# A change to a kernel

A Trainium2 kernel in Tile. Each change is traced through the code before it is run; then its result is given, and at the end why.

## The inputs

From the reference program:

~~~python
D_MODEL = 1024
BATCH = 1
SEQ = 512
DEPTH = 1
CHUNK = 64
SSD_EXPAND = 2
SSD_INNER = SSD_EXPAND * D_MODEL
SSD_HEADDIM = 64
SSD_HEADS = SSD_INNER // SSD_HEADDIM
SSD_GROUPS = 4
SSD_STATE = 128
SSD_CONV = 4
SSD_XBC = SSD_INNER + 2 * SSD_GROUPS * SSD_STATE
SSD_CHUNK = CHUNK
ATT_HEADS = 16
ATT_HEADDIM = 64
ATT_LATENT = 256
IDX_HEADS = 8
IDX_HEADDIM = 64
TOPK_MAX = 256
Q_BLOCK = 128
REL_BUCKETS = 32
REL_MAX_DIST = 128
D_FF = 2816
FFN_CONV = 3
DN_ALPHA = (2.0 * DEPTH) ** 0.25
DN_BETA = (8.0 * DEPTH) ** -0.25
LN_EPS = 1e-5
kernel_name = "hybrid_ssd_dsa_gated_deepnorm_block"
~~~

The reference program's inputs, by name, type and shape:

~~~text
x: float32 [1, 512, 1024]
ln_in_g: float32 [1024]
ln_in_b: float32 [1024]
w_in: float32 [1, 1024, 9064]
ssd_conv_w: float32 [1, 4, 3072]
ssd_conv_b: float32 [1, 3072]
ssd_dt_bias: float32 [1, 32]
ssd_A_log: float32 [1, 32]
ssd_D: float32 [1, 32]
ssd_norm_g: float32 [1, 2048]
att_kv_norm_g: float32 [1, 256]
att_w_uk: float32 [1, 16, 256, 64]
att_w_uv: float32 [1, 16, 256, 64]
idx_k_norm_g: float32 [1, 64]
idx_k_norm_b: float32 [1, 64]
rel_bias: float32 [32, 16]
w_br_ssd: float32 [1, 2048, 1024]
w_br_att: float32 [1, 1024, 1024]
w_out: float32 [1, 1024, 1024]
ln1_g: float32 [1, 1024]
ln1_b: float32 [1, 1024]
ffn_w_up: float32 [1, 1024, 5632]
ffn_conv_w: float32 [1, 3, 5632]
ffn_conv_b: float32 [1, 5632]
ffn_w_down: float32 [1, 2816, 1024]
ln2_g: float32 [1, 1024]
ln2_b: float32 [1, 1024]
~~~

## The kernel

This version passes the check below. Parts that the changes do not touch are left out, as marked.

~~~python
import itertools
import math
import numpy as np
import concourse.bass as bass
from concourse import mybir
from concourse._compat import with_exitstack
F32 = mybir.dt.float32
F32R = mybir.dt.float32r
AF = mybir.ActivationFunctionType
OP = mybir.AluOpType
PSUM = bass.MemoryType.PSUM
DRAM = bass.MemoryType.DRAM
P = 128
T = 512
NT = T // P
D = 1024
KD = D // P
NG = 4
NH = 32
FF = 2816
KF = FF // P
AH = 16
NP = AH // 2
EPS = 1e-5
ALPHA = 2.0 ** 0.25
BIG = 1e30
TOPK = 128
UW = 384
ATT_GATES = 2
SSD_GATES = 2
UNITS_A = [n / 18 for n in (0, 1, 1, 4, 2)]
UNITS_B = [n / 18 for n in (1, 2, 2, 5)]
PAD = 72
NOSYNC = mybir.DependencyInfo(mybir.DependencyClass.NoSync, mybir.DependencyReason.DATA)
VECS = [("ln_in_g", KD), ("ln_in_b", KD), ("kv_g", 2), ("conv_w", 96), ("conv_b", 24), ("norm_g", 16),
        ("ln1_g", KD), ("ln1_b", KD), ("ffn_w", 132), ("ffn_b", 44)]
ROWS = [("dt_bias", NH), ("A_log", NH), ("idx_g", 64), ("idx_b", 64), ("D", NH)]
def _offsets(parts):
    o, out = 0, {}
    for name, n in parts:
        out[name] = slice(o, o + n)
        o += n
    return out, o
def bcast(ap, n, parts=P):
    return bass.AP(tensor=ap.tensor, offset=ap.offset, ap=[[0, parts], [1, n]])
def tok(i):
    return slice(i * P, (i + 1) * P)
def half_of2(h):
    return slice(h * D, (h + 1) * D)
def half_of(h):
    return slice(h * T, (h + 1) * T)
@with_exitstack
def block_kernel(ctx, tc, A, out):
    nc = tc.nc
    E = ctx.enter_context
    cst = E(tc.tile_pool(name="cst", bufs=1))
    sml = E(tc.tile_pool(name="sml", bufs=2))
    wrw = E(tc.tile_pool(name="wrw", bufs=4))
    whl = E(tc.tile_pool(name="whl", bufs=3))
    dram = E(tc.tile_pool(name="dram", bufs=1, space=DRAM))
    ps_ = E(tc.tile_pool(name="ps", bufs=1, space=PSUM))
    pad = E(tc.tile_pool(name="pad", bufs=1, side="right"))
    pad.tile([P, PAD], F32, name="pad")
    wk = E(tc.tile_pool(name="wk", bufs=1, side="right"))
    BUFS = {"k4": 2, "g4": 2, "xs": 8, "v": 6, "y8": 2, "m2": 11, "xd": 4, "cv": 3, "e2": 2, "tn": 4, "to": 2, "kl": 2}
    def wt(tag, shape, name, dtype=F32):
        return wk.tile(shape, dtype, name=name, tag=tag, bufs=BUFS[tag])
    spread = ["m2", "m2", "xd", "m2", "cv", "m2", "m2", "xd", "m2", "cv", "m2", "xd", "m2", "cv", "m2", "xd"]
    spr = [0]
    def w16(name):
        spr[0] += 1
        return wt(spread[spr[0] % 16], [P, T], name, F32R)
    def ct(shape, name, dtype=F32):
        return cst.tile(shape, dtype, name=name, tag=name)
    def st(shape, name):
        return sml.tile(shape, F32, name=name, tag=name)
    def ps(tag, bufs=1):
        return ps_.tile([P, T], F32, name="p" + tag, tag=tag, bufs=bufs)
    def acc_tile():
        return ps("acc", 3)
    def tr_tile():
        return ps("tr", 2)
    rot = [0]
    def any_tile(tags):
        rot[0] += 1
        return ps(tags[rot[0] % len(tags)])
    def v3(t, n=NT, m=P):
        return t[:, :n * m].rearrange("p (a b) -> p a b", a=n)
    def flat(t):
        return t.rearrange("p a b -> p (a b)")
    xt = []
    for i in range(NT):
        t = wt("k4" if i < 2 else "g4", [P, D], "x")
        nc.sync.dma_start(t, A["x"][tok(i)])
        xt.append(t)
    raws = [wrw.tile([P, D], F32, name="wraw", tag="wraw") for _ in range(4)]
# ... lines 97 to 124 left out
    def rsqrt_small(src, scale, eps, n, i=0):
        v = st([P, n], f"rs_v{n}_{i}")
        nc.vector.tensor_scalar(v, src, scale, eps, OP.mult, OP.add)
        y = st([P, n], f"rs_y{n}_{i}")
        last_pow[0] = nc.gpsimd.tensor_tensor(y, v, mhalf[:, :n], OP.pow)
        return y
    def split(hi, lo, src):
        nc.scalar.activation(hi, src, AF.Copy)
        return nc.vector.tensor_tensor(lo, src, hi.bitcast(F32), OP.subtract)
    def wload(src, ahead=400, dst=None):
        cols = src.shape[1]
        with tc.high_priority(offset=ahead):
            raw = wrw.tile([P, D], F32, name="wraw", tag="wraw")
            last_w[0] = nc.sync.dma_start(raw[:, :cols], src)
            if dst is None:
                hi = whl.tile([P, D], F32R, name="whi", tag="whi")
                lo = whl.tile([P, D], F32R, name="wlo", tag="wlo")
            else:
                hi, lo = dst
            nc.scalar.activation(hi[:, :cols], raw[:, :cols], AF.Copy)
# ... lines 145 to 147 left out
    def w_halves(name, s):
        with tc.high_priority(offset=400):
            raw = wrw.tile([P, D], F32, name="wraw", tag="wraw")
            last_w[0] = nc.sync.dma_start(raw, A[name][s])
            w = [[w16("wh") for _ in range(2)] for _ in range(2)]
            for h in range(2):
                split(w[0][h], w[1][h], raw[:, half_of(h)])
        return w
    def w_(name, s, **kw):
        return wload(A[name][s], **kw)
    last_pe, chain = [None], [False]
    def pe(ins):
        if chain[0] and last_pe[0] is not None:
            tc.add_manual_dep(ins, last_pe[0].name, NOSYNC, reason="order")
        last_pe[0] = ins
    def mm(p, a, b, start, stop):
        pe(nc.tensor.matmul(p, a, b, start=start, stop=stop).ins)
    def mm_t(p, a, b):
        pe(nc.tensor.transpose(p, a, b).ins)
    def mm3(p, w, ws, r, first, last):
        mm(p, w[0][:, ws], r[0], start=first, stop=False)
        mm(p, w[1][:, ws], r[0], start=False, stop=False)
        mm(p, w[0][:, ws], r[1], start=False, stop=last)
    def proj(p, w, rhs, off=0, m=P, part=None):
        n = len(rhs)
        for k in range(*(part or (0, n))):
            mm3(p, w, slice(off + k * m, off + (k + 1) * m), rhs[k], k == 0, k == n - 1)
    def proj_h(w, p=None):
        p = p or acc_tile()
        proj(p, w, hT)
        return p
    def tok_mm(p, x, w, i, h, first, last):
        for j, (a, b) in enumerate(((0, 0), (1, 0), (0, 1))):
            nc.tensor.matmul(p, x[a][:, tok(i)], w[b][h], start=first and j == 0, stop=last and j == 2)
    def halves(w):
        return [[t[:, half_of(h)] for h in range(2)] for t in w]
    def ln_stats(src, i=0):
        s = st([P, 2, 6], "ln_st")
        for j in range(2):
            nc.vector.bn_stats(s[:, j], src[:, half_of(j)])
        mv = st([P, 2], f"ln_mv{i % 4}")
        nc.vector.bn_aggr(mv, s)
        return mv, rsqrt_small(mv[:, 1:2], 1.0, EPS, 1, i)
    def rms_root(sqs, n):
        s4 = ps("b")
        for i in range(NT):
            for j, sq in enumerate(sqs):
                mm(s4[:, i:i + 1], sq[:, tok(i)], ones[:, 0:1], start=j == 0, stop=j == len(sqs) - 1)
        return rsqrt_small(s4[:, :NT], 1.0 / n, EPS, NT)
    def rms_bcast(r):
        rb = ps("c")
        for i in range(NT):
            mm_t(rb[:, tok(i)], r[:, i:i + 1].to_broadcast([P, P]), ident)
        return rb
    def steps(p, w, rhs, off=0):
        for k in range(len(rhs)):
            proj(p, w, rhs, off=off, part=(k, k + 1))
            if k < len(rhs) - 1:
                yield
    def stack_parts(even, odd, p, scale, cols):
        for dst, b in ((even, 0), (odd, 64)):
            src = p[b:b + 64, cols]
            nc.scalar.activation(dst[b:b + 64], src, AF.Copy, scale=scale)
            nc.vector.scalar_tensor_tensor(dst[64 - b:P - b], src, scale, dst[b:b + 64].bitcast(F32),
                                           OP.mult, OP.subtract)
    htok_d = dram.tile([P, NT, D], F32, name="htok_d")
    ac_d = dram.tile([NH, T], F32, name="ac_d")
    ea_d = dram.tile([NH, T], F32, name="ea_d")
    rb_d = dram.tile([AH, UW], F32, name="rb_d")
    rs_d = dram.tile([AH, P, UW], F32, name="rs_d")
    ga_d = dram.tile([KD, P, T], F32, name="ga_d")
    ms_c = tc.tile_pool(name="mssd", bufs=1)
    mssd = ms_c.__enter__().tile([P, KD, T], F32, name="mssd")
    kp_c = tc.tile_pool(name="keep", bufs=1)
    kp = kp_c.__enter__()
    hhi = kp.tile([P, KD, T], F32R, name="hhi")
    hlo = kp.tile([P, KD, T], F32R, name="hlo")
    hT = [(hhi[:, k], hlo[:, k]) for k in range(KD)]
    maskt = [kp.tile([P, P * (i + 1)], F32, name=f"mask{i}", tag=f"mask{i}") for i in range(NT)]
    ckhi = kp.tile([P, 2, T], F32R, name="ckhi")
    cklo = kp.tile([P, 2, T], F32R, name="cklo")
    ckn = [(ckhi[:, k], cklo[:, k]) for k in range(2)]
    SH = [P, NT, NH]
    dt, dts, acT, cd = [kp.tile(SH, F32, name=n, tag=n) for n in ("dt", "dts", "acT", "cd")]
    m8 = kp.tile([P, 8], F32, name="m8")
    nc.scalar.activation(st([P, 1], "warm"), ones[:, :1], AF.Copy)
    line = {}
    def put(eng, i):
        if eng in line:
            tc.add_manual_dep(i.ins, line[eng].name, NOSYNC, reason="order")
        line[eng] = i.ins
        return i
    V, S, G = "vector", "scalar", "gpsimd"
    rss, mvs, nms = [], [], []
    for i, t in enumerate(xt):
        s = st([P, 2, 6], f"x_st{i}")
        for j in range(2):
# ... lines 245 to 248 left out
        if i < 3:
            put(G, nc.gpsimd.tensor_scalar(v, mv[:, 1:2], 1.0, EPS, OP.mult, OP.add))
        else:
            put(V, nc.vector.tensor_scalar(v, mv[:, 1:2], 1.0, EPS, OP.mult, OP.add))
        last_pow[0] = put(G, nc.gpsimd.tensor_tensor(y, v, mhalf[:, :1], OP.pow))
# ... lines 254 to 256 left out
    whls = [[whl.tile([P, D], F32R, name=n, tag=n) for n in ("whi", "wlo")] for _ in range(2)]
    y8s = [flat(wt("y8", [P, 4, T], "wq", F32R)) for _ in range(2)]
    wq = [whls[0]] + [[y[:, half_of2(j)] for y in y8s] for j in range(2)] + [whls[1]]
    def small(t, ks=slice(0, KD)):
        return t.rearrange("p (k m) -> p k m", m=P)[:, ks, :104]
    def w_hi(j, ks=slice(0, KD)):
        a, b = (small(t, ks) if j == 0 else t for t in (wq[j][0], raws[j]))
        put(S, nc.scalar.activation(a, b, AF.Copy))
    def w_lo(j):
        a, b, c = (small(t) if j == 0 else t for t in (wq[j][1], raws[j], wq[j][0]))
        put(V, nc.vector.tensor_tensor(a, b, c.bitcast(F32), OP.subtract))
    chain[0] = True
    trs = [acc_tile() for _ in range(3)] + [tr_tile() for _ in range(2)] + [ps(t) for t in "abc"]
    def warm(n):
        for _ in range(n):
            mm(trs[7][:, 3 * P:], ones, ones, start=True, stop=True)
    warm(20)
    for i, t in enumerate(xt):
        if i < 3:
            put(S, nc.scalar.activation(t, t, AF.Identity, bias=nms[i], scale=rss[i]))
        else:
            for j in range(2):
                x_ = t[:, half_of(j)]
# ... lines 280 to 286 left out
    def evict(k):
        hfs[k] = wt("v", [P, T], "hf")
        g_, b_ = vec["ln_in_g"][:, k:k + 1], vec["ln_in_b"][:, k:k + 1]
        if k in (1, 3, 5):
            put(S, nc.scalar.activation(hfs[k], trs[k], AF.Identity, bias=b_, scale=g_))
        else:
            put(V, nc.vector.tensor_scalar(hfs[k], trs[k], g_, b_, OP.mult, OP.add))
    def h_hi(k):
        put(S, nc.scalar.activation(hhi[:, k], hfs[k], AF.Copy))
    def h_lo(k):
        put(V, nc.vector.tensor_tensor(hlo[:, k], hfs[k], hhi[:, k].bitcast(F32), OP.subtract))
# ... lines 298 to 308 left out
    h_lo(2)
    evict(3)
    h_hi(3)
    evict(6)
    h_lo(3)
    w_hi(0, slice(4, KD))
    w_lo(0)
    h_hi(4)
    h_lo(4)
    w_hi(2)
    evict(5)
    evict(7)
    for k in (5, 6, 7):
        h_hi(k)
        h_lo(k)
    w_hi(3)
    for j in range(1, 4):
        w_lo(j)
    accs = [acc_tile() for _ in range(3)]
    hTq = [(a[:, P:], b[:, P:]) for a, b in hT]
    TQ = T - P
    first = [(accs[0][:104], wq[0], 104, hT), (accs[1][:, :TQ], wq[1], P, hTq), (accs[2][:, :TQ], wq[2], P, hTq)]
    def his(j, *ks):
        p, w, m, r = first[j]
        for k in ks:
            for x_ in r[k]:
                mm(p, w[0][:, k * P:k * P + m], x_, start=k == 0 and x_ is r[k][0], stop=False)
    def los(j, *ks):
        p, w, m, r = first[j]
        for k in ks:
            mm(p, w[1][:, k * P:k * P + m], r[k][0], start=False, stop=k == KD - 1)
    his(0, 0, 1)
    his(1, 0, 1)
    for k in (2, 3):
        his(0, k)
        his(1, k)
    los(0, 0, 1, 2, 3)
    his(0, 4)
    his(1, 4)
    his(2, 0, 1, 2)
    his(0, 5)
    his(1, 5)
    his(2, 3, 4, 5)
    for k in (6, 7):
        for j in range(3):
            his(j, k)
    los(0, 4, 5, 6, 7)
    los(1, *range(KD))
    los(2, *range(KD))
    chain[0] = False
    for b in range(2):
        hs = slice(b * 64, (b + 1) * 64)
        nc.vector.tensor_copy(Dv[hs], row["D"][hs].rearrange("p (q b) -> p b q", b=2)[:, b])
    smallT = wt("m2", [104, T], "smallT")
    nc.scalar.activation(smallT, accs[0][:104], AF.Copy)
    qis = [wt("y8", [P, 4, T - P], "qi", F32R) for _ in range(2)]
    qi = [qis[h // 4][:, h % 4] for h in range(8)]
    for j in range(2):
        stack_parts(qi[2 * j], qi[2 * j + 1], accs[1 + j], 1.0, slice(0, TQ))
    for j in range(2, 4):
        p = any_tile("abc")
        proj(p[:, :TQ], wq[3] if j == 2 else w_("w_qi", j), hTq)
        stack_parts(qi[2 * j], qi[2 * j + 1], p, 1.0, slice(0, TQ))
    smt = wt("xs", [P, NT, 104], "smt")
    tr = v3(tr_tile(), NT, 104)
    for i in range(NT):
        nc.tensor.transpose(tr[:, i], smallT[:, tok(i)], ident[:104, :104])
    nc.vector.tensor_copy(smt, tr)
    sp1 = wt("m2", [P, T], "sp1")
    wi = sp1[:, 160:192].rearrange("p (a b) -> p a b", a=NT)
    nc.vector.tensor_scalar(wi, smt[:, :, 96:104], 8.0 ** -0.5 * 64.0 ** -0.5, None, OP.mult)
    ikey = [None, None]
    def index_keys():
        mv4 = sp1[:, 192:200].rearrange("p (a b) -> p a b", a=NT)
        for i in range(NT):
            s = st([P, 6], "kst")
            nc.vector.bn_stats(s, smt[:, i, :64])
            nc.vector.bn_aggr(mv4[:, i], s)
        rs4 = rsqrt_small(mv4[:, :, 1], 1.0, EPS, NT)
        kn = wt("xs", [P, NT, 2, 64], "kn")
        for i in range(NT):
            nc.vector.tensor_scalar(kn[:, i, 0], smt[:, i, :64], mv4[:, i, 0:1], rs4[:, i:i + 1],
                                    OP.subtract, OP.mult)
        K4 = [P, NT, 64]
        nc.vector.tensor_tensor(kn[:, :, 0], kn[:, :, 0], row["idx_g"][:, None, :].to_broadcast(K4), OP.mult)
        nc.vector.tensor_tensor(kn[:, :, 1], kn[:, :, 0], row["idx_b"][:, None, :].to_broadcast(K4), OP.add)
        nc.vector.tensor_copy(kn[:, :, 0], kn[:, :, 1])
        khi, klo = [wt("xs", [P, T], n, F32R) for n in ("khi", "klo")]
        ikey[:] = khi, klo
        tr = tr_tile()
        for i in range(NT):
            nc.tensor.transpose(tr[:, tok(i)], kn[:, i].rearrange("p a b -> p (a b)"), ident)
        split(khi, klo, tr)
    def scores():
        khi, klo = ikey
        nc.vector.memset(maskt[0], 0.0)
        nc.vector.memset(maskt[0][:64, 64:], BIG)
        for i in range(1, NT):
            K = P * (i + 1)
            S = maskt[i]
            for h in range(8):
                p = tr_tile()
                mm(p[:, :K], qi[h][:, tok(i - 1)], khi[:, :K], start=True, stop=False)
                mm(p[:, :K], qi[h][:, tok(i - 1)], klo[:, :K], start=False, stop=True)
                r = wt("v", [P, T], "rel")
                nc.scalar.activation(r[:, :K], p[:, :K], AF.Relu)
                if h == 0:
                    nc.vector.tensor_scalar(S, r[:, :K], wi[:, i, 0:1], None, OP.mult)
                else:
                    nc.vector.scalar_tensor_tensor(S, r[:, :K], wi[:, i, h:h + 1], S, OP.mult, OP.add)
                if h == 7:
                    nc.vector.memset(S[:64, K - 64:], -3.0e38)
                yield
    def decays():
        dt4 = wt("m2", [P, 4, NT, NH], "dt4")
        u, e, s, s2 = [dt4[:, c] for c in range(4)]
        a = sp1[:, :NT * NH].rearrange("p (a b) -> p a b", a=NT)
        nc.vector.tensor_tensor(u, smt[:, :, 64:96], row["dt_bias"][:, None, :].to_broadcast(SH), OP.add)
        nc.vector.scalar_tensor_tensor(e, u, -1.0, u, OP.mult, OP.max)
        nc.scalar.activation(e, e, AF.Exp, scale=-1.0)
        nc.vector.tensor_scalar(s, e, 2.0, None, OP.add)
        nc.vector.reciprocal(s, s)
        nc.vector.tensor_tensor(s, s, e, OP.mult)
        nc.vector.tensor_tensor(s2, s, s, OP.mult)
        nc.vector.tensor_scalar(e, s2, 1.0 / 15.0, None, OP.mult)
        for c in (13, 11, 9, 7, 5, 3):
            nc.vector.scalar_tensor_tensor(e, e, 1.0 / c, s2, OP.add, OP.mult)
        nc.vector.scalar_tensor_tensor(e, e, 1.0, s, OP.add, OP.mult)
        nc.vector.tensor_scalar(u, u, 0.0, None, OP.max)
        nc.vector.scalar_tensor_tensor(dt, e, 2.0, u, OP.mult, OP.add)
        eA = sp1[:, 128:160]
        with tc.issue_after(last_pow[0].ins):
            nc.gpsimd.tensor_tensor(eA, e_t, row["A_log"], OP.pow)
        nc.vector.scalar_tensor_tensor(a, dt, -1.0, eA[:, None, :].to_broadcast(SH), OP.mult, OP.mult)
        ar = wt("m2", [NH, T], "ar")
        p = ps("c")
        for c in range(NT):
            nc.tensor.matmul(p[:NH, tok(c)], a[:, c], upper, start=True, stop=True)
        nc.scalar.activation(ar, p[:NH], AF.Copy)
        nc.sync.dma_start(ac_d, ar)
        ear = wt("m2", [NH, T], "ear")
        nc.scalar.activation(ear, ar, AF.Exp)
        nc.sync.dma_start(ea_d, ear)
        p = ps("c")
        for c in range(NT):
            nc.tensor.transpose(p[:, c * NH:(c + 1) * NH], ar[:, tok(c)], ident[:NH, :NH])
        nc.vector.tensor_copy(flat(acT), p[:, :NT * NH])
        p = ps("c")
        nc.tensor.matmul(p[:, :NT * NH], lastrow, flat(acT), start=True, stop=True)
        nc.scalar.activation(flat(cd), p[:, :NT * NH], AF.Exp)
        nc.vector.tensor_tensor(flat(u), p[:, :NT * NH], flat(acT), OP.subtract)
        nc.scalar.activation(u, u, AF.Exp)
        nc.vector.tensor_tensor(dts, dt, u, OP.mult)
    def latents():
        ck = [wt("xs", [P, T], "ck") for _ in range(2)]
        cks = [wt("m2", [P, T], "cks") for _ in range(2)]
        for j in range(2):
            p = proj_h(w_("w_ckv", j))
            nc.scalar.activation(ck[j], p, AF.Copy)
            nc.scalar.activation(cks[j], p, AF.Square)
        rb = rms_bcast(rms_root(cks, 256))
        for j in range(2):
            nc.vector.scalar_tensor_tensor(ck[j], ck[j], vec["kv_g"][:, j:j + 1], rb, OP.mult, OP.mult)
            split(ckhi[:, j], cklo[:, j], ck[j])
    def select(i, after):
        S = maskt[i]
        for r in range(TOPK // 8):
            if r == 0:
                with tc.issue_after(after.ins):
                    nc.vector.max(out=m8, in_=S)
            else:
                nc.vector.max(out=m8, in_=S)
            nc.vector.match_replace(out=S, in_to_replace=m8, in_values=S, imm_value=-3.4e38)
        nc.vector.tensor_scalar(S, S, -3.2e38, BIG, OP.is_ge, OP.mult)
    cwb = ct([P, 120], "cwb")
    nc.vector.tensor_scalar(cwb, pvec[:, voff["conv_w"].start:voff["conv_b"].stop], 0.5, None, OP.mult)
    ngh = ct([P, 16], "ngh")
    nc.vector.tensor_scalar(ngh, vec["norm_g"], 0.5, None, OP.mult)
    def conv_silu(dst, p, c):
        y = wt("cv", [P, T], "cv")
        nc.scalar.activation(y, p, AF.Identity, bias=cwb[:, 96 + c:97 + c], scale=cwb[:, 72 + c:73 + c])
        for k in (2, 1, 0):
            d = 3 - k
            nc.vector.scalar_tensor_tensor(y[:, d:], p[:, :T - d], cwb[:, 24 * k + c:24 * k + c + 1],
                                           y[:, d:], OP.mult, OP.add)
        nc.scalar.activation(dst, y, AF.Tanh)
        nc.vector.scalar_tensor_tensor(dst, dst, 1.0, y, OP.add, OP.mult)
    def in_b(g):
        bc = wt("k4", [P, 2, T], "bc")
        sins[g] = {"BT": bc[:, 0], "CT": bc[:, 1], "xs": [], "core": [], "v": []}
        p = acc_tile()
        yield from steps(p, w_("w_xbc", 16 + g), hT)
        conv_silu(bc[:, 0], p, 16 + g)
        yield
    def in_c(g):
        p = acc_tile()
        yield from steps(p, w_("w_xbc", 20 + g), hT)
        conv_silu(sins[g]["CT"], p, 20 + g)
        yield
    def in_x(g, j):
        p = acc_tile()
        yield from steps(p, w_("w_xbc", 4 * g + j), hT)
        xj = wt("xs", [P, T], "xs")
        conv_silu(xj, p, 4 * g + j)
        sins[g]["xs"].append(xj)
        yield
    def in_z(g, j):
        p = acc_tile()
        yield from steps(p, w_("w_z", 4 * g + j), hT)
        zs = wt("m2", [P, T], "zs")
        nc.scalar.activation(zs, p, AF.Tanh, scale=0.5)
        nc.vector.scalar_tensor_tensor(zs, zs, 1.0, p, OP.add, OP.mult)
        sins[g]["z", j] = zs
        ssd_gate(g, j)
        yield
    def out_br(g, s):
        w = w_("w_br_ssd", 4 * g + s)
        for j in range(2):
            n = 2 * s + j
            p = acc_tile()
            yield from steps(p, w, sins[g]["y"], off=T * j)
            if g == 0:
                nc.scalar.activation(mssd[:, n], p, AF.Copy)
            else:
                nc.vector.tensor_tensor(mssd[:, n], mssd[:, n], p, OP.add)
            yield
    def out_ga(n):
        p = acc_tile()
        yield from steps(p, w_("w_ga", n), hT)
        sg = wt("m2", [P, T], "sga")
        nc.scalar.activation(sg, p, AF.Tanh, scale=0.5)
        nc.sync.dma_start(ga_d[n], sg)
        yield
    def ssd_b(g):
        tr = v3(tr_tile())
        for c in range(NT):
            mm_t(tr[:, c], sins[g]["BT"][:, tok(c)], ident)
        bt = sins[g]["bt"] = wt("m2", [P, NT, P], "bt")
        nc.scalar.activation(bt, tr, AF.Copy)
    def ssd_cb(g):
        s_ = sins[g]
        tr = v3(tr_tile())
        for c in range(NT):
            mm(tr[:, c], s_["BT"][:, tok(c)], s_["CT"][:, tok(c)], start=True, stop=True)
        cbm = s_["cbm"] = wt("m2", [P, NT, P], "cbm")
        nc.vector.tensor_tensor(cbm, tr, upper[:, None, :].to_broadcast([P, NT, P]), OP.mult)
    def ssd_x(g, j):
        s_ = sins[g]
        x_ = s_["xs"][j]
        h0 = 2 * (4 * g + j)
        G = wt("g4", [P, 2, NT, P], "G")
        nc.sync.dma_start(G.rearrange("p a c l -> p a (c l)"),
                          bass.AP(tensor=ac_d.tensor, offset=ac_d.offset + h0 * T,
                                  ap=[[0, P], [T, 2], [1, T]]))
        eaB = wt("e2", [P, T], "eaB")
        for b in range(2):
            nc.sync.dma_start(eaB[b * 64:(b + 1) * 64], bcast(ea_d[h0 + b:h0 + b + 1, :], T, 64))
        tr = v3(tr_tile())
        for c in range(NT):
            mm_t(tr[:, c], x_[:, tok(c)], ident)
        X4, X3 = [P, NT, 2, 64], [P, NT - 1, 2, 64]
        xd = wt("xd", X4, "xd")
        xdd = wt("xd", X3, "xdd")
        tr4 = tr.rearrange("p c (h d) -> p c h d", h=2)
        hs2 = slice(h0, h0 + 2)
        nc.vector.tensor_tensor(xdd, tr4[:, :NT - 1], dts[:, :NT - 1, hs2, None].to_broadcast(X3), OP.mult)
        nc.vector.tensor_tensor(xd, tr4, dt[:, :, hs2, None].to_broadcast(X4), OP.mult)
        s_["core", j] = [xd, xdd, G, eaB, None]
    def ssd_g(g, j, n):
        G = sins[g]["core", j][2]
        h, c0 = n // 2, n % 2 * 2
        q = 2 * (4 * g + j) + h
        for c in range(c0, c0 + 2):
            nc.scalar.activation(G[:, h, c], G[:, h, c], AF.Relu, bias=acT[:, c, q:q + 1], scale=-1.0)
        if n == 3:
            nc.scalar.activation(G, G, AF.Exp, scale=-1.0)
    def ssd_gm(g, j):
        G = sins[g]["core", j][2]
        nc.vector.tensor_tensor(G, G, sins[g]["cbm"][:, None].to_broadcast([P, 2, NT, P]), OP.mult)
    def ssd_s(g, j, bank):
        s_ = sins[g]
        xd, xdd, G, eaB, _ = s_["core", j]
        h0 = 2 * (4 * g + j)
        sp = v3(ps(bank), NT - 1)
        for c in range(NT - 1):
            mm(sp[:, c], s_["bt"][:, c], xdd[:, c].rearrange("p h d -> p (h d)"), start=True, stop=True)
        pv = wt("m2", [P, NT - 1, P], "pv")
        nc.scalar.activation(pv[:, 0], sp[:, 0], AF.Copy)
        for c in range(1, NT - 1):
            for h in range(2):
                hs = slice(h * 64, (h + 1) * 64)
                nc.vector.scalar_tensor_tensor(pv[:, c, hs], pv[:, c - 1, hs],
                                               cd[:, c, h0 + h:h0 + h + 1], sp[:, c, hs],
                                               OP.mult, OP.add)
        s_["core", j][4] = pv
    def ssd_y(g, j):
        s_ = sins[g]
        xd, xdd, G, eaB, pv = s_["core", j]
        yo = ps("b")
        for c in range(1, NT):
            mm(yo[:, tok(c)], pv[:, c - 1], s_["CT"][:, tok(c)], start=True, stop=True)
        nc.vector.tensor_tensor(eaB[:, P:], yo[:, P:], eaB[:, P:], OP.mult)
    def ssd_d(g, js):
        s_ = sins[g]
        yds = [ps(t) for t in "ca"]
        for j, yd in zip(js, yds):
            xd, xdd, G, eaB, pv = s_["core", j]
            for c in range(NT):
                for h in range(2):
                    mm(yd[h * 64:(h + 1) * 64, tok(c)], xd[:, c, h], G[:, h, c], start=True, stop=True)
        for j, yd in zip(js, yds):
            q = 4 * g + j
            eaB = s_["core", j][3]
            v = wt("v", [P, T], "v")
            last_v[0] = nc.vector.scalar_tensor_tensor(v, s_["xs"][j], Dv[:, q:q + 1], yd, OP.mult, OP.add)
            nc.gpsimd.tensor_tensor(v[:, P:], v[:, P:], eaB[:, P:], OP.add)
            s_["v"].append(v)
            ssd_gate(g, j)
    def ssd_gate(g, j):
        s_ = sins[g]
        if len(s_["v"]) <= j or ("z", j) not in s_:
            return
        v = s_["v"][j]
        nc.gpsimd.tensor_tensor(v, v, s_["z", j], OP.mult)
        if "ssum" not in s_:
            s_["ssum"] = wt("m2", [P, T], "ssum")
            nc.scalar.activation(s_["ssum"], v, AF.Square)
        else:
            sq = wt("m2", [P, T], "sq")
            nc.scalar.activation(sq, v, AF.Square)
            nc.gpsimd.tensor_tensor(s_["ssum"], s_["ssum"], sq, OP.add)
    AT = (2, 6, 13, 18, 28, 32, 40)
    def ssd_root(g):
        sins[g]["r"] = rms_root([sins[g]["ssum"]], 4 * T)
    def ssd_norm(g):
        vs = sins[g]["v"]
        rb = rms_bcast(sins[g]["r"])
        yhi = wt("y8", [P, 4, T], "yhi", F32R)
        ylo = wt("y8", [P, 4, T], "ylo", F32R)
        for j in range(4):
            q = 4 * g + j
            nc.vector.scalar_tensor_tensor(vs[j], vs[j], ngh[:, q:q + 1], rb, OP.mult, OP.mult)
            split(yhi[:, j], ylo[:, j], vs[j])
        sins[g]["y"] = [(yhi[:, j], ylo[:, j]) for j in range(4)]
    def gate(sg, w):
        nc.scalar.activation(sg, proj_h(w), AF.Tanh, scale=0.5)
    def gate_att(n):
        sg = wt("m2", [P, T], "sga")
        gate(sg, w_("w_ga", n))
        nc.sync.dma_start(ga_d[n], sg)
    t5 = []
    def t5_load():
        ohb = wt("m2", [32, T], "ohb")
        nc.sync.dma_start(ohb[:, :UW], A["t5_onehot"])
        nc.sync.dma_start(ohb[:, UW:UW + AH], A["rel_bias"])
        t5.append(ohb)
    def t5_rows():
        oh, rbias = t5[0][:, :UW], t5[0][:, UW:UW + AH]
        rf = wt("m2", [AH, T], "rf")
        rrow, rfar = rf[:, :UW], rf[:, UW:UW + 1]
        p = tr_tile()
        mm(p[:AH, :UW], rbias, oh, start=True, stop=True)
        nc.vector.tensor_copy(rfar, p[:AH, 0:1])
        nc.vector.tensor_scalar(rrow, p[:AH, :UW], rfar, -1.0, OP.subtract, OP.mult)
        nc.sync.dma_start(rb_d, rrow)
        nc.sync.dma_start(rs_d, bass.AP(tensor=rb_d.tensor, offset=rb_d.offset, ap=[[UW, AH], [0, P], [1, UW]]))
    decays()
    latents()
    index_keys()
    sins, last_v, pins, ga = {}, [None], [], SSD_GATES
    score = scores()
    def run(projs, items):
        k = 0
        for p in projs:
            for _ in p:
                for f, *args in items.get(k, ()):
                    f(*args)
                k += 1
        assert k > max(items), (k, items)
    def pair(g, j, at, more=(), root=10, norm=20):
        items = {}
        more = [*more]
        if g and not j:
            more += [(root, ssd_root, g - 1), (norm, ssd_norm, g - 1)]
        x0, x1, s0, s1, y0, y1, d = at
        for n in range(4):
            more += [(x0 + 3 + 2 * n, ssd_g, g, j, n), (x1 + 4 + 2 * n, ssd_g, g, j + 1, n)]
        more += [(x0, ssd_x, g, j), (x1, ssd_x, g, j + 1), (s0, ssd_s, g, j, "a"), (s1, ssd_s, g, j + 1, "b"),
                 (s1 + 2, ssd_gm, g, j), (s1 + 5, ssd_gm, g, j + 1),
                 (y0, ssd_y, g, j), (y1, ssd_y, g, j + 1), (d, ssd_d, g, (j, j + 1))]
        for k, *f in more:
            items.setdefault(k, []).append(f)
        return items
    def scored(*ks):
        return [(k, next, score, None) for k in ks]
    def pin():
        pins.append(last_v[0])
    chain[0], last_pe[0] = True, None
    first_items = {k: [f] for k, *f in scored(*range(33, 48, 2))}
    first_items[26] = [(ssd_b, 0)]
    first_items[44] = [(ssd_cb, 0)]
    run([in_b(0), in_c(0), out_ga(0), in_x(0, 0), out_ga(1), in_x(0, 1)], first_items)
    run([in_x(0, 2), in_z(0, 0), in_x(0, 3), in_z(0, 1), in_b(1)],
        pair(0, 0, (2, 10, 14, 19, 26, 29, 36), scored(*range(1, 40, 3))))
    run([in_x(1, 0), in_x(1, 1), in_z(0, 2), in_c(1), in_z(0, 3), in_x(1, 2)],
        pair(0, 2, AT, [*scored(3, 5, 7), (21, ssd_b, 1)]))
    for g in (1, 2):
        run([in_x(g, 3), in_z(g, 0), in_b(g + 1), in_z(g, 1), out_br(g - 1, 0), out_br(g - 1, 1), in_c(g + 1)],
            pair(g, 0, AT, [(1, ssd_cb, 1), (18, t5_load), (46, t5_rows)] if g == 1 else ()))
        run([in_x(g + 1, 0), in_z(g, 2), out_br(g - 1, 2), in_x(g + 1, 1), in_z(g, 3), out_br(g - 1, 3),
             in_x(g + 1, 2)], pair(g, 2, AT, [(11, ssd_b, g + 1), (21, ssd_cb, g + 1), (42, pin)]))
    run([in_x(3, 3), in_z(3, 0), in_z(3, 1), out_br(2, 0), out_br(2, 1)],
        pair(3, 0, (0, 4, 11, 16, 25, 28, 36), [(37, pin)], norm=18))
    run([in_z(3, 2), in_z(3, 3), out_br(2, 2), out_br(2, 3)],
        pair(3, 2, (0, 3, 9, 14, 23, 25, 30)))
    chain[0] = False
    V = {}
    def values():
        for n in range(2):
            w = w_("w_uv", n, ahead=900)
            for i in range(NT):
                p = acc_tile()
                for k in range(2):
                    ws = half_of(k)
                    for j, (x_, y_) in enumerate(((ckhi, 0), (cklo, 0), (ckhi, 1))):
                        mm(p, x_[:, k, tok(i)], w[y_][:, ws], start=k == 0 and j == 0, stop=k == 1 and j == 2)
                V[i, n] = wt("xs", [P, T], "V")
                nc.scalar.activation(V[i, n], p, AF.Copy)
                yield
    yT = [None] * KD
    wk_ = [None]
    def pair_in(r, res):
        if r % 4 == 0:
            wk_[0] = w_("w_uk", r // 4)
        w = w_("w_q", r)
        p = acc_tile()
        yield from steps(p, wk_[0], ckn, off=256 * (r % 4))
        Kh = wt("k4", [P, 2, T], "Kh", F32R)
        Kl = [wt(t, [P, T], "Kl", F32R) for t in ("e2", "kl")]
        for hh, b in ((0, 0), (1, 64)):
            hs, os_ = slice(b, b + 64), slice(64 - b, P - b)
            nc.scalar.activation(Kh[hs, hh], p[hs], AF.Copy)
            nc.gpsimd.memset(Kl[hh][os_].bitcast(F32), 0.0)
            nc.vector.tensor_tensor(Kl[hh][hs], p[hs], Kh[hs, hh].bitcast(F32), OP.subtract)
            nc.vector.tensor_copy(Kh[os_, hh], Kh[hs, hh].bitcast(F32))
        yield
        p = acc_tile()
        yield from steps(p, w, hT)
        Q = wt("g4", [P, 2, T], "Q", F32R)
        stack_parts(Q[:, 0], Q[:, 1], p, -0.125, slice(0, T))
        res[:] = Q, Kh, Kl
        yield
    def gate_steps(n, att):
        w = w_("w_ga" if att else "w_gs", n)
        p = acc_tile()
        yield from steps(p, w, hT)
        sg = wt("m2", [P, T], "sgs")
        nc.scalar.activation(sg, p, AF.Tanh, scale=0.5)
        if att:
            nc.sync.dma_start(ga_d[n], sg)
        else:
            nc.vector.scalar_tensor_tensor(mssd[:, n], sg, 1.0, mssd[:, n], OP.add, OP.mult)
        yield
    class Head:
        def __init__(self, h, Q, Kh, Kl):
            self.qk = Q, Kh, Kl
            self.hh = h % 2
            self.toe = wt("to", [P, 2 * P], "toe")
            nc.sync.dma_start(self.toe, bass.AP(tensor=rs_d.tensor, offset=rs_d.offset + h * P * UW + P - 1,
                                                ap=[[UW - 1, P], [1, 2 * P]]))
            self.mn, self.mf, self.sm = [st([P, NT], n) for n in ("mn", "mf", "sm")]
            l01 = wt("v", [P, T], "l")
            self.L = [l01[:, :P], l01[:, P:3 * P]]
        def exp(self, i):
            Q, Kh, Kl = self.qk
            hh = self.hh
            K = P * (i + 1)
            f = max(K - 2 * P, 0)
            tm = wt("tn", [P, 2 * P], "tm")
            nc.gpsimd.tensor_tensor(tm[:, :K - f], maskt[i][:, f:], self.toe[:, 2 * P - K + f:], OP.add)
            p = tr_tile()
            mm(p[:, :K], Q[:, hh, tok(i)], Kh[:, hh, :K], start=True, stop=False)
            mm(p[:, :K], Q[:, hh, tok(i)], Kl[hh][:, :K], start=False, stop=True)
            if i > 1:
                self.L.append(wt("v", [P, T], "l"))
            l = self.L[i]
            ic = slice(i, i + 1)
            if f:
                nc.vector.tensor_tensor_reduce(l[:, :f], p[:, :f], maskt[i][:, :f], scale=1.0, scalar=3.0e38,
                                               op0=OP.add, op1=OP.min, accum_out=self.mf[:, ic])
            nc.vector.tensor_tensor_reduce(l[:, f:K], p[:, f:K], tm[:, :K - f], scale=1.0,
                                           scalar=self.mf[:, ic] if f else 3.0e38,
                                           op0=OP.add, op1=OP.min, accum_out=self.mn[:, ic])
            nc.scalar.activation(l[:, :K], l[:, :K], AF.Exp, bias=self.mn[:, ic], scale=-1.0,
                                 accum_out=self.sm[:, ic])
        def transpose(self, i):
            if i == 0:
                self.pt = wt("y8", [P, 3, T], "pt")
                self.rc = st([P, NT], "rc")
                nc.vector.reciprocal(self.rc, self.sm)
            K = P * (i + 1)
            l = self.L[i]
            nc.vector.tensor_scalar(l[:, :K], l[:, :K], self.rc[:, i:i + 1], None, OP.mult)
            tr = v3(any_tile("ab"))
            for j in range(i + 1):
                mm_t(tr[:, j], l[:, tok(j)], ident)
            m = min(i + 1, 3)
            nc.vector.tensor_copy(self.pt[:, :m, tok(i)], tr[:, :m])
            if i == 3:
                nc.scalar.activation(self.pt[:, 1, :P], tr[:, 3], AF.Copy)
    def pair_out(r, PT):
        o = ps("c")
        n, hb = divmod(2 * r, 8)
        for j in range(NT):
            for hh in (1, 0):
                hs = slice(hh * 64, (hh + 1) * 64)
                rhs = PT[hh][:, j, j * P:] if j < 3 else PT[hh][:, 1, :P]
                with tc.high_priority(offset=400):
                    mm(o[hs, j * P:], V[j, n][:, (hb + hh) * 64:(hb + hh + 1) * 64], rhs,
                       start=j == 0, stop=j == NT - 1)
        yT[r] = (w16("yahi"), w16("yalo"))
        split(*yT[r], o)
    def drain(it):
        for _ in it:
            pass
# ... lines 834 to 841 left out
    for s in range(4):
        drain(out_br(NG - 1, s))
    vals = values()
    chain[0] = True
    heads, work, units, plan, done = [], iter(()), 0, 0, 0
    def fill(share):
        nonlocal plan, done
        plan += share * units
        while done < round(plan):
            next(work, None)
            done += 1
    for h in range(AH + 1):
        r, hh = divmod(h, 2)
        if hh == 0:
            drain(work)
            qkv, nxt = nxt, []
            parts = [pair_in(r + 1, nxt)] if r < NP - 1 else []
            if r < NP:
                parts.append(gate_steps(r, False))
# ... lines 861 to 882 left out
    chain[0] = False
    h1 = [wt("k4" if i < 2 else "g4", [P, D], "h1") for i in range(NT)]
    lir = {(n, j): wt("m2" if j else "e2", [P, T], "li" + n) for j in range(2) for n in "gb"}
    with tc.issue_after(last_w[0].ins):
        for (n, j), t in lir.items():
# ... lines 888 to 890 left out
    for i in range(NT):
        for j in range(2):
            t = h1[i][:, half_of(j)]
            nc.gpsimd.tensor_tensor(t, t, lir["g", j], OP.mult)
            nc.gpsimd.tensor_tensor(t, t, lir["b", j], OP.add)
    mlos = [wt("y8", [P, 4, T], "mlo", F32R) for _ in range(2)]
    mT = []
    for n in range(KD):
        w = w_("w_br_att", n)
        sg = wt("v", [P, T], "sg")
        with tc.issue_after(last_w[0].ins):
# ... lines 902 to 912 left out
    KR, KW = 2, 5
    h1p = E(tc.tile_pool(name="h1T", bufs=1, reuse_waits="tile"))
    h1hi, h1lo = [h1p.tile([P, KD, T], F32R, name=n, tag=n) for n in ("h1hi", "h1lo")]
    h1T = [(h1hi[:, k], h1lo[:, k]) for k in range(KD)]
    wo_c = tc.tile_pool(name="wout", bufs=1, reuse_waits="tile")
    wop = wo_c.__enter__()
    accs = [tr_tile(), tr_tile()] + [acc_tile() for _ in range(3)] + [ps(t) for t in "abc"]
    for k in range(KR):
        w = halves(w_("w_out", k))
        for i in range(NT):
            for h in range(2):
                tok_mm(accs[2 * i + h], mT[k], w, i, h, k == 0, False)
    wo = {}
    for k in range(KR, KW):
        d = [wop.tile([P, D], F32R, name=f"wo{k}{j}", tag=f"wo{k}{j}") for j in range(2)]
        wo[k] = halves(w_("w_out", k, dst=d))
    for k in range(KW, KD):
        wo[k] = w_halves("w_out", k)
# ... lines 931 to 934 left out
    for i in range(NT):
# ... lines 936 to 941 left out
        for j in range(2):
            t = h1[i][:, half_of(j)]
            if j == 1 and i < NT - 1:
                nc.vector.tensor_scalar(t, t, mv[:, 0:1], rs, OP.subtract, OP.mult)
                nc.gpsimd.tensor_tensor(t, t, l1r["g", j], OP.mult)
                nc.gpsimd.tensor_tensor(t, t, l1r["b", j], OP.add)
            else:
                nc.vector.scalar_tensor_tensor(t, t, mv[:, 0:1], l1r["g", j], OP.subtract, OP.mult)
                nc.vector.scalar_tensor_tensor(t, t, rs, l1r["b", j], OP.mult, OP.add)
# ... lines 951 to 956 left out
    NL = 15
    fp = E(tc.tile_pool(name="f", bufs=1, reuse_waits="tile"))
    f8 = {}
    def f_tile(c):
        if c < NL:
            return fp.tile([P, T], F32R, name=f"f{c}", tag=f"f{c}")
# ... lines 963 to 969 left out
        if c % 4 == 0:
            f8[c // 4] = wt("y8", [P, 4, T], "fy", F32R)
        return f8[c // 4][:, c % 4]
    fw, fb = vec["ffn_w"], vec["ffn_b"]
    fT = []
    def up_out(n, pa, pb):
        uv = []
        for j, p in enumerate((pa, pb)):
            c = n + j * KF
            y = wt("v", [P, T], "u")
# ... lines 980 to 989 left out
        fT.append(f)
    w = [w_("w_up", s) for s in range(3)]
    accs = [acc_tile() for _ in range(3)]
    for ts in (slice(0, 2 * P), slice(2 * P, T)):
# ... lines 994 to 996 left out
    for s in range(3, 2 * KF + 1):
# ... lines 998 to 1000 left out
        if s < 2 * KF:
            p = acc_tile() if s % 2 else any_tile("abc")
            proj(p, w_("w_up", s), h1T)
            pend.append(p)
    KL = 4
    accs = [tr_tile(), tr_tile()] + [ps(t) for t in "abc"] + [acc_tile() for _ in range(3)]
    for k in range(KF - KL):
        w = halves(w_("w_down", k))
        for i in range(NT):
            for h in range(2):
# ... lines 1011 to 1019 left out
    def finish(i):
        mv, rs = ends[i]
        for h in range(2):
            t = h1[i][:, half_of(h)]
            if i == NT - 2 and h == 1:
# ... lines 1025 to 1029 left out
                with tc.issue_after(last_pow[0].ins):
                    nc.gpsimd.tensor_tensor(t, t, l2r["b", h], OP.add)
            else:
                nc.vector.scalar_tensor_tensor(t, t, mv[:, 0:1], l2r["g", h], OP.subtract, OP.mult)
                nc.vector.scalar_tensor_tensor(t, t, rs, l2r["b", h], OP.mult, OP.add)
# ... lines 1035 to 1045 left out
def _tiles(w):
    K, N = w.shape
    return np.ascontiguousarray(w.reshape(K // P, P, N // P, P).transpose(2, 1, 0, 3)).reshape(N // P, P, K)
def _chan(v):
    n = v.shape[-1]
    return np.ascontiguousarray(np.moveaxis(v.reshape(-1, n // P, P), 2, 0)).reshape(P, -1)
_THR = [1, 2, 3, 4, 5, 6, 7, 8, 12, 16, 23, 32, 46, 64, 91]
def _layout(inp):
# ... lines 1054 to 1057 left out
    A = {"x": i["x"][0], "w_qi": _tiles(qi), "w_ckv": _tiles(ckv), "w_xbc": _tiles(xbc), "w_z": _tiles(z),
# ... lines 1059 to 1065 left out
    uv = i["att_w_uv"][0].reshape(2, 8, 2, P, 64)
    A["w_uv"] = np.ascontiguousarray(uv.transpose(0, 3, 2, 1, 4)).reshape(2, P, D)
    A["w_br_att"] = _tiles(i["w_br_att"][0])
    A["w_out"] = i["w_out"][0].reshape(KD, P, D)
# ... lines 1070 to 1083 left out
    A["rel_bias"] = i["rel_bias"]
    rel = np.arange(UW) - 255
    n = np.abs(rel)
    b = (n[:, None] >= np.array(_THR)[None]).sum(1) + np.where(rel > 0, 16, 0)
    A["t5_onehot"] = (np.arange(32)[:, None] == b[None]).astype(np.float32)
    return A
def kernel(**inputs):
# ... lines 1091 to 1095 left out
    for name, a in _layout(inputs).items():
        a = np.ascontiguousarray(a)
        arrays[f"in_{name}_dram"] = a
        args[name] = nc.dram_tensor(f"in_{name}_dram", a.shape, mybir.dt.from_np(a.dtype),
                                    kind="ExternalInput").ap()
    out = nc.dram_tensor("out_0_dram", (T, D), F32, kind="ExternalOutput").ap()
# ... lines 1102 to 1106 left out
~~~

## The check

Each version is built for the chip and then run in the instruction-level simulator with its race detector on. The run must end, and the outputs must be finite and agree with the reference within bounds. A version can fail by a data race, a semaphore race, a deadlock, NaN or inf, wrong values, a read of memory that it has not written, or a refusal by the build. The simulator fills memory that was never written with NaN and refuses most reads of bytes that still belong to an earlier tile. Tile gives a tile its slot at its first write; tiles of one tag take their slots in the order in which the code first writes them, while other ready work may be reordered; a deadlock over slots is found when the kernel is built.

## Change 1, to the kernel above

~~~diff
--- before.py
+++ after.py
@@ -403,6 +403,7 @@
         khi, klo = ikey
         nc.vector.memset(maskt[0], 0.0)
         nc.vector.memset(maskt[0][:64, 64:], BIG)
+        rels = [wt("y8", [P, 4, T], "rel") for _ in range(2)]
         for i in range(1, NT):
             K = P * (i + 1)
             S = maskt[i]
@@ -410,7 +411,7 @@
                 p = tr_tile()
                 mm(p[:, :K], qi[h][:, tok(i - 1)], khi[:, :K], start=True, stop=False)
                 mm(p[:, :K], qi[h][:, tok(i - 1)], klo[:, :K], start=False, stop=True)
-                r = wt("v", [P, T], "rel")
+                r = rels[h // 4][:, h % 4]
                 nc.scalar.activation(r[:, :K], p[:, :K], AF.Relu)
                 if h == 0:
                     nc.vector.tensor_scalar(S, r[:, :K], wi[:, i, 0:1], None, OP.mult)
@@ -601,10 +602,10 @@
                                                cd[:, c, h0 + h:h0 + h + 1], sp[:, c, hs],
                                                OP.mult, OP.add)
         s_["core", j][4] = pv
-    def ssd_y(g, j):
+    def ssd_y(g, j, bank):
         s_ = sins[g]
         xd, xdd, G, eaB, pv = s_["core", j]
-        yo = ps("b")
+        yo = ps(bank)
         for c in range(1, NT):
             mm(yo[:, tok(c)], pv[:, c - 1], s_["CT"][:, tok(c)], start=True, stop=True)
         nc.vector.tensor_tensor(eaB[:, P:], yo[:, P:], eaB[:, P:], OP.mult)
@@ -685,7 +686,7 @@
                     f(*args)
                 k += 1
         assert k > max(items), (k, items)
-    def pair(g, j, at, more=(), root=10, norm=20):
+    def pair(g, j, at, more=(), root=11, norm=20):
         items = {}
         more = [*more]
         if g and not j:
@@ -695,7 +696,7 @@
             more += [(x0 + 3 + 2 * n, ssd_g, g, j, n), (x1 + 4 + 2 * n, ssd_g, g, j + 1, n)]
         more += [(x0, ssd_x, g, j), (x1, ssd_x, g, j + 1), (s0, ssd_s, g, j, "a"), (s1, ssd_s, g, j + 1, "b"),
                  (s1 + 2, ssd_gm, g, j), (s1 + 5, ssd_gm, g, j + 1),
-                 (y0, ssd_y, g, j), (y1, ssd_y, g, j + 1), (d, ssd_d, g, (j, j + 1))]
+                 (y0, ssd_y, g, j, "b"), (y1, ssd_y, g, j + 1, "a"), (d, ssd_d, g, (j, j + 1))]
         for k, *f in more:
             items.setdefault(k, []).append(f)
         return items
@@ -709,7 +710,7 @@
     first_items[44] = [(ssd_cb, 0)]
     run([in_b(0), in_c(0), out_ga(0), in_x(0, 0), out_ga(1), in_x(0, 1)], first_items)
     run([in_x(0, 2), in_z(0, 0), in_x(0, 3), in_z(0, 1), in_b(1)],
-        pair(0, 0, (2, 10, 14, 19, 26, 29, 36), scored(*range(1, 40, 3))))
+        pair(0, 0, (2, 12, 15, 21, 28, 31, 37), scored(*range(1, 40, 3))))
     run([in_x(1, 0), in_x(1, 1), in_z(0, 2), in_c(1), in_z(0, 3), in_x(1, 2)],
         pair(0, 2, AT, [*scored(3, 5, 7), (21, ssd_b, 1)]))
     for g in (1, 2):
@@ -717,15 +718,15 @@
             pair(g, 0, AT, [(1, ssd_cb, 1), (18, t5_load), (46, t5_rows)] if g == 1 else ()))
         run([in_x(g + 1, 0), in_z(g, 2), out_br(g - 1, 2), in_x(g + 1, 1), in_z(g, 3), out_br(g - 1, 3),
              in_x(g + 1, 2)], pair(g, 2, AT, [(11, ssd_b, g + 1), (21, ssd_cb, g + 1), (42, pin)]))
-    run([in_x(3, 3), in_z(3, 0), in_z(3, 1), out_br(2, 0), out_br(2, 1)],
-        pair(3, 0, (0, 4, 11, 16, 25, 28, 36), [(37, pin)], norm=18))
-    run([in_z(3, 2), in_z(3, 3), out_br(2, 2), out_br(2, 3)],
+    run([in_x(3, 3), in_z(3, 0), in_z(3, 1), in_z(3, 2), out_br(2, 0)],
+        pair(3, 0, (0, 4, 11, 16, 25, 28, 36), [(37, pin)]))
+    run([out_br(2, 1), in_z(3, 3), out_br(2, 2), out_br(2, 3)],
         pair(3, 2, (0, 3, 9, 14, 23, 25, 30)))
     chain[0] = False
     V = {}
     def values():
-        for n in range(2):
-            w = w_("w_uv", n, ahead=900)
+        ws_ = [w_("w_uv", n, ahead=900) for n in range(2)]
+        for n, w in enumerate(ws_):
             for i in range(NT):
                 p = acc_tile()
                 for k in range(2):
~~~

### Trace

1. The hunks in order.
   - `scores()`: adds `rels = [wt("y8", [P, 4, T], "rel") for _ in range(2)]`, two tiles of tag `y8`.
   - Same function: the relu target changes from a `v` tile per head to `rels[h // 4][:, h % 4]`.
   - `ssd_y`: takes `bank`; `yo = ps(bank)` uses PSUM tag "b" or "a".
   - `pair`: `root` default goes from 10 to 11, and `ssd_y` gets "b" for j and "a" for j + 1.
   - The group 0 pair gets the slots `(2, 12, 15, 21, 28, 31, 37)`.
   - The group 3 runs: `in_z(3, 2)` moves one run earlier and `out_br(2, 1)` one run later; `norm=18` becomes the default 20.
   - `values()`: both `w_uv` loads are traced before the first matmul (tags `wraw`, `whi`, `wlo`).

2. Shapes of the first two hunks. `[P, 4, T]` in F32 is 4 * 512 * 4 = 8192 bytes per partition, the size of the first `y8` tiles (`"wq"`). `h` runs 0..7, so `h // 4` is 0 or 1 and `h % 4` is 0..3. `r[:, :K]` has K = 256, 384 or 512, within T. The relu reads PSUM and writes F32 to SBUF on ScalarE; VectorE then reads r with S in SBUF. The operands are legal, and slot size does not grow.

3. Who holds `y8` when `rels` is first written? `BUFS` has `"y8": 2`. The first printed allocations of the tag, in order: `y8s` (2 tiles, `wq[1]` and `wq[2]`), then `qis = [wt("y8", [P, 4, T - P], "qi", F32R) ...]` (2 tiles), then `rels` (2 tiles), later `yhi` and `ylo`. The `y8s` pair is last read by the projections `his`/`los` for j = 1, 2. The `qis` pair then takes both slots: `stack_parts` fills qi[0..7] before `scores` starts. Writing `rels[0]` therefore needs a slot that a `qis` tile gives up, as does writing `rels[1]`.

4. When does a `qis` tile end? `qi = [qis[h // 4][:, h % 4] for h in range(8)]`, so `qis[0]` holds heads 0..3 and `qis[1]` heads 4..7. The reads are
   `mm(p[:, :K], qi[h][:, tok(i - 1)], khi[:, :K], start=True, stop=False)` and its `klo` twin, for i = 1, 2, 3 and every h. The last read of `qis[0]` is at i = 3, h = 3; that of `qis[1]` is at i = 3, h = 7. A tile's release depends on all its accessors, so neither slot frees before those matmuls run.

5. First trip by hand, i = 1.
   - h = 0: `p = tr_tile()` takes a `tr` slot; two matmuls run; `nc.scalar.activation(r[:, :K], p[:, :K], AF.Relu)` is the first write of `rels[0]`. It needs a `y8` slot, and both belong to `qis`.
   - h = 1: takes the other `tr` slot; its relu writes the same `rels[0]` and cannot go either.
   - h = 2: `ps("tr", 2)` has only two slots. The matmul needs the slot of h = 0 or of h = 1 released, which needs one of these two relus.

6. Can the later matmuls get ahead and free a slot? The release of `qis[0]` needs the matmul at i = 3, h = 3, the twentieth step of the generator. Each step writes a `tr` tile, and the only reader that retires it is the relu of that step. At most two `tr` tiles can be outstanding, so the matmuls stop at the third at the latest. The other `tr` users in between (for example `ssd_cb(0)` at k = 44) draw on the same two slots and add none. Reordering of ready work does not help, because the later matmul is never ready.

7. Could the two sides land in separate memory? `wk.tile(shape, dtype, name=name, tag=tag, bufs=BUFS[tag])` shares one set of two slots by tag; the name "rel" makes no difference. The smaller `qi` shape also sits in those slots, and nothing printed changes `BUFS`. Before the change the relu wrote a `v` tile from a tag of 6 that `qi` does not use, so no such loop existed. The loop is: relu (1, 0) waits for a slot of `qis`; that slot waits for the matmul at (3, 3) or (3, 7); that matmul waits for a `tr` slot; that slot waits for relu (1, 0) or (1, 1), which both write `rels[0]`.

8. Does `scores` certainly run there? `first_items` calls `next(score, None)` at k = 33, 35, ..., 47, which is 8 times; `range(1, 40, 3)` gives 13 and `scored(3, 5, 7)` gives 3, so 24 = 3 * 8 yields. The first call, at k = 33, traces relu (1, 0). The cycle is in the traced program whatever the timing.

9. `ssd_y` in bank "a". Last "a" user of the pair: `ssd_s(g, j, "a")` at s0, read by the `pv` copies; next one: `yds = [ps(t) for t in "ca"]` at d. In the group 0 pair the order is s0 = 15, y1 = 31, d = 37. The second `yo` is read by the multiply into `eaB`, so the tag's single slot is passed on in order. Each output is 3 * 128 columns of one 2 KiB bank. VectorE has one PSUM input (`yo`) and one SBUF input, within the Trainium skill's limit of one PSUM tensor input. This closes.

10. Lengths. `steps` over `hT` yields 7 times plus one, so 8 per `in_*`; `out_br` yields 4 per j, so 8. The group 0 run counts 40 against a maximum of 37. The first group 3 run counts 40 against 37, the second 32 against 30. `assert k > max(items)` holds.

11. Group 3 order. `ssd_norm(2)` at k = 20 sets `sins[2]["y"]`; `out_br(2, 0)` is the fifth entry, so it starts at 32 and finds it. `out_br(2, 1)` comes a run later. `in_z(3, 2)` calls `ssd_gate(3, 2)` early: `len(s_["v"]) <= j` returns, and `ssd_d` gates it later with the stored `("z", 2)`. `zs` holds an `m2` slot longer; whether the 11 suffice cannot be settled in a line, but it comes after step 7.

12. `values()`. Two `whi`/`wlo` pairs are now live together out of 3, so other loads beside them share one slot. `pair_in` holds `wk_[0]` and `w` at once. The lines that start `values` and the first `pair_in` are partly left out, so any second slot loop there stays open.

13. Ranking. The loop of steps 5 to 7 is certain on every schedule and is met while slots are assigned. No data race arises, since the slot wait never lets `rels` overwrite `qi`; no NaN arises, since nothing runs. The `m2` and `whi` pressure of steps 11 and 12 is only possible, and later. The forecast is a deadlock over the `y8` and `tr` slots, found when the kernel is built.

Verdict before the run: it deadlocks (chance of passing: 3 in 100).

### Result

The version deadlocked.

~~~text
DeadlockException: Deadlock detected!
Tile Kl_4539 (needed by I-4545, InstMemset from kernel.py::752) is waiting for a slot of tag 'kl' of pool 'wk' (bufs=2); all of that tag's slots are held by Kl_3892, Kl_4313.
Tile G_1297 (needed by I-1298, InstDMACopy from kernel.py::561) is waiting for a slot of tag 'g4' of pool 'wk' (bufs=2); all of that tag's slots are held by G_1025, G_942.
Tile eaB_1299 (needed by I-1300, InstDMACopy from kernel.py::566) is waiting for a slot of tag 'e2' of pool 'wk' (bufs=2); all of that tag's slots are held by eaB_1027, eaB_944.
Tile whi_996 (needed by I-998, InstActivation from kernel.py::144) is waiting for a slot of tag 'whi' (without tag= or offset=, a tile's tag is its name) of pool 'whl' (bufs=3); all of that tag's slots are held by whi_799, whi_857, whi_924.
Tile rel_811 (needed by I-816, InstActivation from kernel.py::415) is waiting for a slot of tag 'y8' of pool 'wk' (bufs=2); all of that tag's slots are held by qi_382, qi_383.
Tile wraw_1282 (needed by I-1283, InstDMACopy from kernel.py::138) is waiting for a slot of tag 'wraw' (without tag= or offset=, a tile's tag is its name) of pool 'wrw' (bufs=4); all of that tag's slots are held by wraw_1067, wraw_1142, wraw_1203, wraw_994.
Tile ptr_835 (needed by I-836, InstMatmult from kernel.py::164) is waiting for a slot of tag 'tr' of pool 'ps' (bufs=2); all of that tag's slots are held by ptr_813, ptr_824.
If the tiles on a line above must be live at the same time, raise bufs= for their tag or give some of them another tag.
  line 1103, in kernel: with _tile.TileContext(nc, schedule_with_timeline_sim=True) as tc:
~~~

## Trying a fix

Steps 3 to 7 found this loop. `rel_811` needs `y8`, held by `qi_382` and `qi_383`; `ptr_835` waits behind `ptr_813` and `ptr_824`. The repair must give the relu output a tag free of `qi`. `v`, with its six slots, is that tag; the schedule changes stay.

~~~diff
--- before.py
+++ after.py
@@ -404,5 +404,4 @@
         nc.vector.memset(maskt[0], 0.0)
         nc.vector.memset(maskt[0][:64, 64:], BIG)
-        rels = [wt("y8", [P, 4, T], "rel") for _ in range(2)]
         for i in range(1, NT):
             K = P * (i + 1)
@@ -412,5 +411,5 @@
                 mm(p[:, :K], qi[h][:, tok(i - 1)], khi[:, :K], start=True, stop=False)
                 mm(p[:, :K], qi[h][:, tok(i - 1)], klo[:, :K], start=False, stop=True)
-                r = rels[h // 4][:, h % 4]
+                r = wt("v", [P, T], "rel")
                 nc.scalar.activation(r[:, :K], p[:, :K], AF.Relu)
                 if h == 0:
~~~

Each relu can again write a `v` tile and retire its `tr` tile, so the matmuls reach i = 3 and `qi` is released. No space is added. Before group 0's second pair reaches its `ssd_d`, at most two `v` tiles stay live beside the relu tiles. The main remaining risk is `values()`: two `w_uv` pairs, with `wk_[0]`, fill the three `whi` and `wlo` slots, and the interleaving with the projections rests on left-out lines. A second deadlock there is possible. Chance of passing: 72 in 100.

The patched version passed the check.

The run confirms that relu tiles in `v` remove the loop, and that the check, though not a chip, passes the patched version. The fault is cured with no order added. The relu's move out of `v` is given up, so relu and `ssd_d` share six slots again; the schedule and bank changes stay. The forecast's doubt about `values()` rested on left-out lines, and the run met no second deadlock there.

## Why change 1 failed

A tag's slots are shared by every tile that names it, whatever the tile's own name: this comes from `tag=tag, bufs=BUFS[tag]`, and `"y8": 2` leaves two slots. A slot passes on only after the last use of the tile in it, so when all of a tag's slots are held by tiles whose last uses themselves wait for a first write in that tag, that write can never happen. Before the change the relu wrote a `v` tile, and no `qi` tile lives in `v`.

On a chip. The build stops while the instructions are being ordered, so no program exists and nothing reaches a chip.

The trace in hindsight. The deciding steps that hold are 4 to 7. Recounted, the reads of `qis[0]` end at the twentieth step, 8 + 13 + 3 = 24 calls, and the run lengths 40, 40 and 32 all agree.

Step 11's `m2` doubt is settled for the build, since the patched version keeps the moved `in_z(3, 2)`. Step 12 left open a second slot loop, partly over left-out lines. The patched version still loads both `w_uv` tiles first with `ahead=900` and passes, so the build meets no such loop.

To carry over. When a tile is moved to another tag, list which tiles hold that tag's slots at its first write. If no slot is free, check that for at least one tile holding such a slot the last uses do not depend on that very write, whether through data, through an added order such as `chain`, or through the slots of another tag, such as `tr` here.
